# A change to a kernel

A Trainium2 kernel in raw Bass. Each change is traced through the code before it is run; then its result is given, and at the end why.

## The inputs

From the reference program:

~~~python
D_MODEL = 1024
BATCH = 1
SEQ = 256
DEPTH = 2
GRID_W = 64
CTX_LEN = 256
HEAD_DIM = 64
BLOCK = 128
WINDOW = 128
ROPE_BASE = 10000.0
NORM_EPS = 1e-6
NEG_INF = -1e30
N_BRANCH = 4
BRANCH_WIDTH = 256
RW_HEADS = 4
RW_WIDTH = RW_HEADS * HEAD_DIM
RW_DECAY_LORA = 64
RW_AAA_LORA = 64
RW_MV_LORA = 32
RW_GATE_LORA = 128
RW_GN_EPS = 64e-5
SW_HEADS = 4
SW_KV_HEADS = 2
MLA_HEADS = 4
MLA_NOPE = 64
MLA_ROPE = 32
MLA_V = 64
MLA_Q_RANK = 256
MLA_KV_RANK = 128
GA_HEADS = 4
GA_KV_HEADS = 2
D_FF = 3584
N_EXPERTS = 8
TOP_K = 2
D_FF_EXPERT = 3584
MOE_BLOCK = 128
IN_WIDTHS = (4 * RW_WIDTH,
             SW_HEADS * HEAD_DIM, SW_KV_HEADS * HEAD_DIM, SW_KV_HEADS * HEAD_DIM,
             MLA_Q_RANK, MLA_KV_RANK, MLA_ROPE,
             GA_HEADS * HEAD_DIM, GA_KV_HEADS * HEAD_DIM, GA_KV_HEADS * HEAD_DIM,
             N_BRANCH * D_MODEL)
kernel_name = 'hybrid_flow_backbone'
~~~

The reference program's inputs, by name, type and shape:

~~~text
x: float32 [1, 256, 1024]
c: float32 [1, 1024]
ctx: float32 [1, 256, 1024]
c_ctx: float32 [1024]
w_mod: float32 [2, 1024, 6144]
b_mod: float32 [2, 6144]
norm1: float32 [2, 1024]
norm2: float32 [2, 1024]
w_in: float32 [2, 1024, 6560]
w_branch: float32 [2, 4, 256, 1024]
w_out: float32 [2, 1024, 1024]
rw_mu: float32 [2, 2, 1024]
rw_w0: float32 [2, 2, 256]
rw_w1: float32 [2, 2, 256, 64]
rw_w2: float32 [2, 2, 64, 256]
rw_a0: float32 [2, 2, 256]
rw_a1: float32 [2, 2, 256, 64]
rw_a2: float32 [2, 2, 64, 256]
rw_v0: float32 [1, 256]
rw_v1: float32 [1, 256, 32]
rw_v2: float32 [1, 32, 256]
rw_g1: float32 [2, 256, 128]
rw_g2: float32 [2, 128, 256]
rw_k_k: float32 [2, 256]
rw_k_a: float32 [2, 256]
rw_r_k: float32 [2, 256]
rw_ln_w: float32 [2, 256]
rw_ln_b: float32 [2, 256]
sw_sink: float32 [2, 4]
mla_q_norm: float32 [2, 256]
mla_w_uq: float32 [2, 256, 384]
mla_kv_norm: float32 [2, 128]
mla_w_ukv: float32 [2, 128, 512]
ga_q_norm: float32 [2, 64]
ga_k_norm: float32 [2, 64]
ffn_w1: float32 [1, 1024, 3584]
ffn_w3: float32 [1, 1024, 3584]
ffn_w2: float32 [1, 3584, 1024]
moe_router: float32 [1, 1024, 8]
moe_w1: float32 [1, 8, 1024, 3584]
moe_w3: float32 [1, 8, 1024, 3584]
moe_w2: float32 [1, 8, 3584, 1024]
final_norm: float32 [1024]
~~~

## The kernel

This version passes the check below. Parts that the changes do not touch are left out, as marked.

~~~python
import numpy as np
import concourse.bass as bass
from concourse import mybir
from contextlib import ExitStack
P = 128
D = 1024
KD = D // P
CTX = 256
LAT = 256
TOK = CTX + LAT
DEPTH = 2
UW = 2048
UC = UW // KD
RING = 4
MOE_RING = 7
HALF = UW // 2
CH = 128
NCH = TOK // CH
HD = 64
EXPERTS = 8
FF = 3584
FT = FF // P
# ... lines 23 to 25 left out
AHEAD = 3
PASSES = EXPERTS + 3
MOD_UNITS = 6 * D // UC
NEG = -1e30
# ... lines 30 to 48 left out
CN = {}
_n = 0
# ... lines 51 to 57 stand in the diff
FIRST_CN = CN["ident"]
PROJ_UNITS, MERGE_UNITS, OUT_UNITS = 10, 20, 4
MIXER_UNITS = PROJ_UNITS + MERGE_UNITS + OUT_UNITS
FFN_IN_UNITS, FFN_OUT_UNITS = 2 * PAIRS, FT // 2
NORM_MOD_COUNT = 5
DENSE_UNITS = 2 * MOD_UNITS - NORM_MOD_COUNT + 2 * MIXER_UNITS + FFN_IN_UNITS + FFN_OUT_UNITS
# ... lines 64 to 76 left out
LAYER_UNITS = tuple([at - PROJ_UNITS + u for u in range(PROJ_UNITS)] + [at + len(mods) + u for u in range(rest)]
# ... lines 78 to 81 left out
HALVES = [(u, b) for units in LAYER_UNITS for u in units for b in range(2)]
LAYER_END = (2 * len(LAYER_UNITS[0]), len(HALVES))
LAYER_START = (0, LAYER_END[0])
ATT_AT, GATE_AT = 8, 2 * PROJ_UNITS
# ... lines 86 to 101 left out
QC, KC, VC, PTB = 20, 24, 28, 34
PB = (30, 31, 32, 33, 38, 39)
# ... lines 104 to 110 stand in the diff
RAW = (4, 5, 6, 7, 4, 5, 4, 5)
RAW_BEFORE = {4: 0, 5: 1, 6: 4, 7: 5}
class Shifted:
    def __init__(self, ap):
        self.ap = ap
    def __getitem__(self, key):
        rows, cols = key
# ... lines 118 to 121 left out
    def tick(self, sem, *step):
        self.count[sem.name] = self.count.get(sem.name, 0) + 1
        self.marks[step] = (sem.name, self.count[sem.name])
        return sem, 1
# ... lines 126 to 131 left out
def backbone(nc, wstream, small, vecs, consts, router, xin, out, known):
    book = Book(known)
    ALU, ACT, AX = mybir.AluOpType, mybir.ActivationFunctionType, mybir.AxisListType
    ctx = ExitStack()
    with ctx:
        def sb(name, shape, dt=F32):
            return ctx.enter_context(nc.sbuf_tensor(name, shape, dt))
        def sem(name):
            return ctx.enter_context(nc.semaphore(name))
        ring = sb("ring", [P, RING, UW])
# ... lines 142 to 144 left out
        xT = sb("xT", [P, KD, TOK])
        hT_at = nc.sbuf_base
        hT = sb("hT", [P, KD, TOK])
# ... lines 148 to 154 left out
        modT = sb("modT", [P, DEPTH, 48, 2])
        gain = sb("gain", [P, DEPTH, 2, KD, 2])
        mu0 = sb("mu0", [P, KD])
        omka = sb("omka", [P, 2])
        half = sb("half", [P, 2, 2, NCH])
# ... lines 160 to 163 left out
        u1 = sb("u1", [P, 2, 2, HD])
        uu = sb("uu", [P, 2, 2, HD])
        mx = sb("mx", [P, 4])
        nm = sb("nm", [P, 4])
# ... lines 168 to 173 stand in the diff
        unit_used = sem("unit_used")
        x_loaded, vec_loaded, const_loaded = sem("x_loaded"), sem("vec_loaded"), sem("const_loaded")
        small_loaded, router_loaded, out_stored = sem("small_loaded"), sem("router_loaded"), sem("out_stored")
        norm_mods_loaded = sem("norm_mods_loaded")
        products = sem("products")
        vectors = sem("vectors")
        scalars = sem("scalars")
        pooled = sem("pooled")
        tick = book.tick
        by_name = {s.name: s for s in (unit_used, products, vectors, scalars, pooled)}
        def done(*step):
            name, value = book.known.get(step, ("products", 1))
            return by_name[name], value
        def T(i, n=1):
            return arena[:, i, :] if n == 1 else arena[:, i:i + n, :]
        def V(name, i=0, n=1):
            return vec[:, VEC[name] + i:VEC[name] + i + n]
        def C(name, n=128, at=0):
            return cn[:, CN[name] + at:CN[name] + at + n]
        def S(name, at=0, n=128):
            return sm[:, SM[name] + at:SM[name] + at + n]
        def rows(h):
# ... lines 196 to 204 left out
        def X(d, i, j):
# ... lines 206 to 224 left out
        def q_blocks(l):
            lat = [(CTX, TOK), (CTX + P, TOK)]
# ... lines 227 to 245 left out
        def lo(l):
# ... lines 247 to 252 stand in the diff
            q, a = slice(lo(l), TOK), slice(0, TOK)
# ... lines 254 to 260 stand in the diff
        top = sb("top", [P, 2, 2])
        topd = sb("topd", [P, 2])
        over = sb("over", [P, 3, 8])
        over_f = sb("over_f", [P, 5])
        over_i = sb("over_i", [P, 5], I32)
        pass_rank, pass_gate = sb("pass_rank", [P, 2, PASSES + 1]), sb("pass_gate", [P, 2, PASSES + 1])
        ftm = T(0, 4).rearrange("p a b -> p (a b)").rearrange("p (t d) -> p t d", t=2)
        acc = T(4, 4).rearrange("p a b -> p (a b)").rearrange("p (k t) -> p k t", k=KD)
# ... lines 269 to 273 left out
        ring_low = part("weights_low", [P, RING, UW], ring_at)
        more = T(25, 12).rearrange("p a b -> p (a b)").rearrange("p (s w) -> p s w", s=MOE_RING - RING)
        more_low = part("more_weights_low", [P, MOE_RING - RING, UW], tile_at(25))
# ... lines 277 to 289 left out
        def norm_mods(part_):
# ... lines 291 to 297 stand in the diff
            return more_high[:, :] if a == 2 else wh[:, 2 * a:2 * a + 2, :].rearrange("p a w -> p (a w)")
        def half_at(j):
            u, b = HALVES[j]
# ... lines 301 to 307 left out
        ys = part("y_rows_high", [P, D], tile_at(21))
# ... lines 309 to 311 left out
        ptg = part("slot_rows", [P, LAT], tile_at(24))
# ... lines 313 to 323 left out
        def _(sp):
            sp.dma_start(vec[:], vecs).then_inc(vec_loaded, 16)
            for u in range(RING):
                if u == 1:
                    sp.dma_start(xT[:], xin).then_inc(x_loaded, 16)
                sp.dma_start(ring[:, u, :], wstream[u]).then_inc(unit_loaded[u], 16)
# ... lines 330 to 333 left out
            for u in range(RING, DENSE_UNITS):
                if u in norm_mods_at:
                    part_, room_free = norm_mods_at[u]
                    sp.wait_ge(*room_free)
# ... lines 338 to 340 left out
                sp.wait_ge(unit_used, u - RING + 1)
                if u in scratch:
                    sp.wait_ge(*done("hats", scratch[u], 1, 1))
# ... lines 344 to 350 stand in the diff
            with sp.Fori(1, EXPERTS * MOE_UNITS // MOE_RING) as i:
                for s in range(MOE_RING):
                    sp.wait_ge(moe_used, MOE_RING * i + (MOE_UNITS + s - MOE_RING + 1))
                    sp.dma_start(moe_slot(s)[0], wstream[MOE_RING * i + (DENSE_UNITS + s)]).then_inc(moe_loaded[s], 16)
            sp.wait_ge(*done("over"))
            again = sp.value_load(over_i[0:1, 0:1], min_val=0, max_val=3)
            def load(first, j, q):
                s = q % MOE_RING
                sp.wait_ge(moe_used, j * MOE_UNITS + ((EXPERTS + 1) * MOE_UNITS + q - MOE_RING + 1))
                sp.dma_start(moe_slot(s)[0], wstream[first + q]).then_inc(moe_loaded[s], 16)
# ... lines 361 to 379 left out
        def _(pe):
            def mm(o, lhsT, rhs, first=True, last=True):
                return nc.tensor.matmul(o, lhsT, rhs, start=first, stop=last)
# ... lines 383 to 386 left out
            half = [0]
# ... lines 388 to 397 left out
            def project(o, w, stage, l, cols, width=P):
                high, low = h_parts[stage]
# ... lines 400 to 426 left out
            def first_modulation():
                pe.wait_ge(*done("csil rest"))
                for n in range(EARLY_MODS + 1):
                    if n < EARLY_MODS:
                        if n >= 2:
                            pe.wait_ge(*done("mod row", 0, EARLY_ORDER[n - 2]))
# ... lines 433 to 437 left out
                    if n == 0:
                        mean_square(("n1", 0), slice(0, TOK), 4)
            def mean_square(tag, cols, b=0, some=range(KD)):
                for k in some:
                    pe.wait_ge(*done("square", tag, k))
# ... lines 443 to 454 stand in the diff
                for k in range(KD):
                    pe.wait_ge(*done("h low", stage, l, k))
                    at = slice(k * P, (k + 1) * P)
                    for b, (j, *w) in enumerate(halves):
# ... lines 459 to 951 left out
            def gate_product(l, n):
# ... lines 953 to 955 left out
                    pe.wait_ge(*done("gate", l, n - 4))
# ... lines 957 to 962 stand in the diff
                for cp in range(4):
                    for n in range(8 * cp if cp else 2, 8 * cp + 8):
                        gate_product(l, n)
                    if cp == 0:
                        pe.wait_ge(*done("head out", l, last, 1))
# ... lines 968 to 991 left out
                pair = [next_half() for _ in range(2)]
                for t, (j, *w) in enumerate(pair):
                    out_products(t, w, range(KD - 2))
                for t, (j, *w) in enumerate(pair):
                    half_done(out_products(t, w, range(KD - 2, KD)), j, "out product", l, t)
                for t in range(2, KD):
                    j, *w = next_half()
# ... lines 999 to 1010 stand in the diff
                pe.wait_ge(*done("mod", *NORM_MODS[0][-1]))
# ... lines 1012 to 1027 left out
                last = range(FT - 3, FT)
# ... lines 1029 to 1050 left out
            first_modulation()
            for l in range(DEPTH):
# ... lines 1053 to 1060 stand in the diff
                attention_in(l)
                attention(l)
                merge(l)
# ... lines 1064 to 1091 stand in the diff
                        ins = mm(bank[b][:, k * P:(k + 1) * P], ftm[:, t, (4 * b + k) * P:(4 * b + k + 1) * P],
                                 pm[:, 0, t, :], t == 0, t == 1)
# ... lines 1094 to 1100 left out
            def expert_pass(i):
                def by_unit(q, factors, low_done):
                    high, low = moe_high(q), moe_slot(q)[1]
# ... lines 1104 to 1151 left out
                            ins = nc.tensor.transpose(bank[0][:, t * P:(t + 1) * P], pm[:, 0, t, :], C("ident"))
                        ins.then_inc(*tick(e_products, "gates turned"))
                pe.wait_ge(*in_pass(i, "tokens picked"))
                for b in range(2):
                    pe.wait_ge(*(in_pass(i, "added", 3) if b else in_pass(i, "gates kept")))
                    gather_tokens(b).then_inc(*tick(e_products, "gathered", b))
                for q in range(PAIRS):
                    if q == 0:
                        pe.wait_ge(*in_pass(i - 1, "y kept", 0))
                        pe.wait_ge(*in_pass(i - 1, "y kept", 1))
# ... lines 1162 to 1164 left out
                    pe.wait_ge(*in_pass(i, "high", 2 * PAIRS + q))
                    by_unit(2 * PAIRS + q,
                            [(bank[6 + n][:], (gh[:, 2 * q + c, :], gl[:, 2 * q + c, :]),
                              slice(c * D + n * 512, c * D + n * 512 + 512), q == 0 and c == 0, q == PAIRS - 1 and c == 1)
                             for c in range(2) for n in range(2)], in_pass(i, "low", 2 * PAIRS + q))
# ... lines 1170 to 1180 stand in the diff
            pe.wait_ge(*done("over"))
# ... lines 1182 to 1186 left out
            for g in range(4):
                if g >= 2:
                    pe.wait_ge(*done("last added", g - 2))
                else:
                    pe.wait_ge(*in_pass(again + (EXPERTS - 1), "y kept", g))
# ... lines 1192 to 1199 stand in the diff
            def f(o, i, func, **kw):
                return nc.scalar.activation(o, i, func, **kw)
            def own():
                act.wait_ge(scalars, book.reached(scalars))
            def root(o, i, scale, eps, *step):
                f(o, i, ACT.Sqrt, scale=scale, bias=eps).then_inc(*tick(scalars, *step))
            def square(tag, k, cols):
# ... lines 1207 to 1213 stand in the diff
                    act.wait_ge(*done("residual", *after, k))
                    square(tag, k, cols)
                    if tag[0] == "n2" and k < KD // 2:
# ... lines 1217 to 1222 stand in the diff
            def h_high(stage, l, k, cols):
                high, _ = h_parts[stage]
                f(high[:, k, cols], hT[:, k, cols], ACT.Copy).then_inc(*tick(scalars, "h high", stage, l, k))
            def modulate(l, which, cols_of, stage=None, some=range(KD)):
                for k in some:
                    act.wait_ge(*done("x scaled", (f"n{which}", l), k))
# ... lines 1229 to 1288 left out
            act.dma_start(router_w[:], router).then_inc(router_loaded, 16)
            def first_high(q):
                act.wait_ge(moe_loaded[q], 16)
                f(moe_high(q), moe_slot(q)[0], ACT.Copy).then_inc(*tick(scalars, "first high", q))
# ... lines 1293 to 1299 stand in the diff
                act.wait_ge(*done("shift weights", l))
                def inner():
                    for n, (name, func, dst) in enumerate((("w1", ACT.Tanh, TH_), ("a1", ACT.Copy, AH_),
                                                           ("g1", ACT.Sigmoid, GH_), ("v1", ACT.Copy, VH_))[:3 + l]):
# ... lines 1304 to 1576 left out
                squares(("n2", l), cols, (l, 1), 4, at + FFN_AT, KD if l else KD // 2)
# ... lines 1578 to 1584 stand in the diff
                    def hidden_high(k):
                        act.wait_ge(*done("hidden", l, k))
                        f(hid_high[:, k % 4, :], T(k), ACT.Copy).then_inc(*tick(scalars, "hidden high", l, k))
# ... lines 1588 to 1595 left out
                    for k in range(FT):
                        weights_high(at + DOWN_AT + k + 1)
# ... lines 1598 to 1613 stand in the diff
                    f(o, src, ACT.Copy).then_inc(*tick(e_scalars, *name))
                def high(q):
                    act.wait_ge(moe_loaded[q % MOE_RING], i * (16 * MOE_UNITS // MOE_RING) + 16 * (q // MOE_RING + 1))
                    act.wait_ge(*in_pass(i, "spent", q - AHEAD))
                    f(moe_high(q), moe_slot(q)[0], ACT.Copy).then_inc(*tick(e_scalars, "high", q))
                def next_high(q):
                    act.wait_ge(moe_loaded[q], (i + 1) * (16 * MOE_UNITS // MOE_RING) + 16)
                    act.wait_ge(*in_pass(i, "spent", MOE_UNITS - AHEAD + q))
                    f(moe_high(q), moe_slot(q)[0], ACT.Copy).then_inc(*tick(e_scalars, "next high", q))
# ... lines 1623 to 1646 left out
                for q in range(AHEAD):
                    if q == AHEAD - 1:
                        act.wait_ge(*in_pass(i, "gates kept"))
                        act.wait_ge(*in_pass(i, "spent", MOE_UNITS - 1))
                        for n in range(2):
                            f(ys[:, n * 512:(n + 1) * 512], bank[6 + n][:], ACT.Copy, scale=slot_gate)\
                                .then_inc(*tick(e_scalars, "y high", n))
                    next_high(q)
                act.wait_ge(*in_pass(i, "next high", AHEAD - 1))
                f(es[:, 3:4], V("eps"), ACT.Copy)
                book.known_next[("pass", e_scalars.name)] = book.reached(e_scalars)
            for b in range(2):
                act.wait_ge(*done("first gathered", b))
                f(xh[:, 4 * b:4 * b + 4, :], bank[b][:].rearrange("p (k t) -> p k t", k=4), ACT.Copy)\
# ... lines 1661 to 1666 stand in the diff
            again = act.value_load(over_i[0:1, 0:1], min_val=0, max_val=3)
# ... lines 1668 to 1673 left out
        def _(dve):
            vx = nc.vector
            def own():
                dve.wait_ge(vectors, book.reached(vectors))
            def step(ins, *name):
                ins.then_inc(*tick(vectors, *name))
            fresh = [0]
            def chain(ins):
                fresh[0] += 1
                ins.then_inc(*tick(vectors, "chain", fresh[0]))
                own()
            def gains(l, which, pair=None):
                first, count = (0, KD) if pair is None else (2 * pair, 2)
                dve.wait_ge(*done("mod", l, (MOD_UNITS - 1 if which else EARLY_MODS - 1) if pair is None else
                                  EARLY_MODS // 2 + pair))
                sc = modT[:, l, 24 * which + 8 + first:24 * which + 8 + first + count, :]
                g = V(("norm1", "norm2")[which], KD * l + first, count).unsqueeze(2).to_broadcast([P, count, 2])
                step(vx.scalar_tensor_tensor(gain[:, l, which, first:first + count], sc, 1.0, g, ALU.add, ALU.mult),
                     "gains", l, which, first // 2)
# ... lines 1693 to 1704 stand in the diff
                for k in range(KD + 4 if stage else KD):
                    if k >= 4 and stage:
                        if early and k in (8, 10):
                            gains(0, 0, k // 2 - 2)
# ... lines 1709 to 1716 stand in the diff
                    j = split[0]
                    split[0] += 1
                    u, cols = half_at(j)
                    dve.wait_ge(*done("weights high", j))
                    step(vx.tensor_tensor(ring_low[:, u % RING, cols], ring[:, u % RING, cols],
                                          wh[:, j % 4, :].bitcast(F32), ALU.subtract), "weights low", j)
            def h_low(stage, l, k, cols):
                high, low = h_parts[stage]
                dve.wait_ge(*done("h high", stage, l, k))
# ... lines 1726 to 1734 left out
            def features(l):
                at = LAYER_START[l]
                weights_low(at + 4)
                for i, t in enumerate(IN_ORDER):
                    dve.wait_ge(*done("f0", l, t))
                    raw = T(RAW[i]).rearrange("p (s n) -> p s n", s=2)
# ... lines 1741 to 1804 left out
                    ins = vx.tensor_tensor_scan(s[:, cc], C("ones"), w[:, cc], 0.0, ALU.mult, ALU.add)
# ... lines 1806 to 1898 left out
                step(vx.tensor_tensor(FG_of[n % 2][:, 0], DD[:, 1], mask("eye64"), ALU.add), "F1", l, n)
# ... lines 1900 to 1945 left out
                step(vx.tensor_tensor(FG_of[n % 2][:, 1], DD[:, 0], mask("eye64"), ALU.add), "G1", l, n)
# ... lines 1947 to 2022 left out
            def attention(l):
                pairs = pairs_of(l)
                scale = [HD ** -0.5, 96 ** -0.5, HD ** -0.5]
# ... lines 2026 to 2055 left out
                for n in range(steps_of(l)):
# ... lines 2057 to 2061 left out
                        head_out(n - 3)
                    for k in gate_tiles_of(l, n - 1):
# ... lines 2064 to 2069 stand in the diff
                for cols, s in segs:
                    ins = vx.scalar_tensor_tensor(xT[:, t, cols], src[:, cols], modT[:, l, g0, s:s + 1], xT[:, t, cols],
                                                  ALU.mult, ALU.add)
                step(ins, "residual", l, which, t)
            def add_square(tag, k, cols):
                dve.wait_ge(*done("square", tag, k))
# ... lines 2076 to 2078 left out
            def merge(l):
# ... lines 2080 to 2110 left out
                for t in range(KD):
# ... lines 2112 to 2123 stand in the diff
            dve.wait_ge(vec_loaded, 16)
            for l in range(DEPTH):
# ... lines 2126 to 2130 left out
                scans(l)
                head_norm(l)
# ... lines 2133 to 2138 stand in the diff
                    at = LAYER_START[l]
                    weights_low(at + FFN_AT + 4)
                    def hidden_low(k):
                        dve.wait_ge(*done("hidden high", l, k))
# ... lines 2143 to 2157 left out
                    for t in range(KD):
                        dve.wait_ge(*done("down product", l, t))
                        residual(l, 2, t, bank[t])
# ... lines 2161 to 2189 stand in the diff
                                           ALU.is_equal)
                return ins
            dve.wait_ge(*done("ranks"))
            chain(vx.tensor_tensor(rank8[:], bank[6][:, 0:16].rearrange("p (t e) -> p t e", t=2), picked[:], ALU.mult))
# ... lines 2194 to 2199 stand in the diff
            for b in range(2):
                dve.wait_ge(*done("first kept", b))
# ... lines 2202 to 2204 left out
            dve.wait_ge(*done("first high", AHEAD - 1))
            dve.sem_inc(e_vectors, per_pass(e_vectors))
            dve.wait_ge(*done("top exp"))
# ... lines 2208 to 2217 left out
                chain(vx.tensor_tensor_scan(over[:, 1, :], C("ones", 8), over[:, 0, :], 0.0, ALU.mult, ALU.add))
# ... lines 2219 to 2228 left out
                chain(vx.tensor_tensor(over[:, 2, :], over[:, 2, :], C("lane8", 8), ALU.mult))
# ... lines 2230 to 2236 left out
                    ins = vx.tensor_scalar(pm[:, 1, t, :], C("iota", SLOTS), pass_rank[:, t, bass.ds(i, 1)],
                                           pass_gate[:, t, bass.ds(i, 1)], ALU.is_equal, ALU.mult)
# ... lines 2239 to 2308 left out
            for g in range(4):
                dve.wait_ge(*done("last scattered", g))
                step(add_rows(g), "last added", g)
                own()
# ... lines 2313 to 2322 stand in the diff
            rw_a0, rw_a1, rw_a2, rw_v0, rw_v1, rw_v2, rw_g1, rw_g2, rw_k_k, rw_k_a, rw_r_k, rw_ln_w, rw_ln_b,
            sw_sink, mla_q_norm, mla_w_uq, mla_kv_norm, mla_w_ukv, ga_q_norm, ga_k_norm, ffn_w1, ffn_w3, ffn_w2,
            moe_router, moe_w1, moe_w3, moe_w2, final_norm):
    stream = np.zeros((ALL_UNITS, P, UW), np.float32)
    n = 0
    def put(tiles):
        nonlocal n
        k, _, w = tiles.shape
        for b in range(2):
            stream[n].reshape(P, 2, KD, P)[:, b, :k, :max(0, min(P, w - b * P))] = tiles[:, :, b * P:b * P + P].transpose(1, 0, 2)
        n += 1
# ... lines 2334 to 2395 left out
    for l in range(DEPTH):
        def fill(name, m):
            small[l, :m.shape[0], SM[name]:SM[name] + m.shape[1]] = m
        def two(m):
# ... lines 2400 to 2422 left out
    vecs[:, VEC["sink"]:VEC["sink"] + 8] = sw_sink[:, [0, 3, 1, 2]].reshape(1, 8)
# ... lines 2424 to 2431 stand in the diff
    def put(name, m):
        cn[:m.shape[0], CN[name]:CN[name] + m.shape[1]] = m
    row, col = np.arange(P)[:, None], np.arange(P)[None, :]
# ... lines 2435 to 2438 left out
    for name, upper in (("0", True), ("1", False)):
# ... lines 2440 to 2443 left out
        put("near" + name, np.tile((strict & near)[:HD, :HD], (2, 1)) * 1.0)
        put("far" + name, np.tile((strict & ~near)[:HD, :HD], (2, 1)) * 1.0)
    put("eye64", np.tile(np.eye(HD), (2, 1)))
# ... lines 2447 to 2459 left out
    put("cos64", np.tile(np.cos(a), (4, 1)))
    put("sin64", np.tile(np.sin(a), (4, 1)))
    put("rot64", np.kron(np.eye(2), turn(HD)))
    a = angles(32)
    put("cos96", np.concatenate([np.ones((HD, LAT)), np.tile(np.cos(a), (2, 1))]))
    put("sin96", np.concatenate([np.zeros((HD, LAT)), np.tile(np.sin(a), (2, 1))]))
    m = np.zeros((96, 96))
    m[HD:, HD:] = turn(32)
    put("rot96", m)
    q = np.arange(LAT)[:, None]
    k = np.arange(LAT)[None, :]
# ... lines 2471 to 2477 stand in the diff
    return cn
def kernel(**inputs):
    import concourse.bacc as bacc
    from concourse.bass_utils import run_bass_kernel_spmd as run
    stream, small, vecs, router, xin = layouts(**{k: np.asarray(v) for k, v in inputs.items()})
# ... lines 2483 to 2493 left out
~~~

## The check

Each version is built for the chip and then run in the instruction-level simulator with its race detector on. The run must end, and the outputs must be finite and agree with the reference within bounds. A version can fail by a data race, a semaphore race, a deadlock, NaN or inf, wrong values, a read of memory that it has not written, or a refusal by the build. The simulator fills memory that was never written with NaN and refuses most reads of bytes that still belong to an earlier tile.

## Change 1, to the kernel above

~~~diff
--- before.py
+++ after.py
@@ -51,7 +51,7 @@
 for _name, _w in (("ones", 128), ("sel", 4), ("ident", 128), ("heads", 128), ("rot64", 128), ("rot96", 128), ("tri", 128),
                   ("cos64", 256), ("sin64", 256), ("cos96", 256), ("sin96", 256), ("band", 512),
                   ("strict0", 128), ("strict1", 128), ("incl0", 128), ("incl1", 128),
-                  ("near0", 64), ("near1", 64), ("far0", 64), ("far1", 64), ("eye64", 64), ("iota", 256), ("lane8", 8), ("sel8", 8)):
+                  ("near0", 64), ("near1", 64), ("far0", 64), ("far1", 64), ("eye64", 64), ("iota", 256), ("lane8", 8)):
     CN[_name] = _n
     _n += _w
 NCN = _n
@@ -104,7 +104,7 @@
 SQ = (2, 4, 5, 6, 7)
 ROPE_AT = 2
 ROWS = 43
-LOGIT_ROWS = ROWS
+TURN_BANK = (2, 7, 3, 5)
 MT, SG, MTMP = 20, 30, 38
 NSQ, NR = {"n1": 16, "n2": 30, "final": 30}, {"n1": 24, "n2": 38, "final": 38}
 IN_ORDER = (6, 7, 2, 3, 4, 5, 0, 1)
@@ -168,6 +168,7 @@
         dn = sb("dn", [P, 4])
         es = sb("es", [P, 4])
         rs = sb("rs", [P, 4])
+        token_root = sb("token_root", [P, 4])
         bank = [ctx.enter_context(nc.psum_tensor(f"bank{i}", [P, TOK], F32)) for i in range(8)]
         unit_loaded = [sem(f"unit_loaded{i}") for i in range(RING)]
         moe_loaded = [sem(f"moe_loaded{i}") for i in range(MOE_RING)]
@@ -247,6 +248,8 @@
             return 0 if l < DEPTH - 1 else CTX
         def key_only(l, name):
             return 0 if name in ("swk", "gak", "kpe", "ga_k", "mla_kv") else lo(l)
+        def token_blocks(cols):
+            return list(enumerate(range(cols.start, cols.stop, P)))
         def acc_tokens(t):
             return Shifted(acc[:, t, :])
         def attention_products(l):
@@ -254,7 +257,9 @@
             return [(CQ, P, q), (CQ + 1, P, q), (CKV, P, a), (KPE, 96, a), (GAQ, P, q), (GAQ + 1, P, q),
                     (GAK, P, a), (SWK, P, a), (SWQ, P, q), (SWQ + 1, P, q)]
         spread = T(KDIR_ + 1).rearrange("p (c n) -> p c n", c=NCH)
-        router_w = sb("router_w", [P, KD, 32])
+        router_w = sb("router_w", [P, KD, EXPERTS])
+        router_gain, router_shift = sb("router_gain", [P, KD, EXPERTS]), sb("router_shift", [P, KD, EXPERTS])
+        shift_logit = sb("shift_logit", [P, EXPERTS])
         logit, pick1, pick2 = sb("logit", [P, 2, 8]), sb("pick1", [P, 2, 8]), sb("pick2", [P, 2, 8])
         picked = sb("picked", [P, 2, 8])
         scan8, gate8, rank8 = sb("scan8", [P, 2, 8]), sb("gate8", [P, 2, 8]), sb("rank8", [P, 2, 8])
@@ -291,7 +296,8 @@
             return list(enumerate(NORM_MODS[part_])), ((5, 6, 7), (1, 2))[part_]
         def moe_slot(q):
             s = q % MOE_RING
-            return (ring[:, s, :], ring_low[:, s, :]) if s < RING else (more[:, s - RING, :], more_low[:, s - RING, :])
+            r = (DENSE_UNITS + s) % RING
+            return (ring[:, r, :], ring_low[:, r, :]) if s < RING else (more[:, s - RING, :], more_low[:, s - RING, :])
         more_high = part("more_weights_high", [P, UW], tile_at(37))
         def moe_high(q):
             a = q % AHEAD
@@ -344,7 +350,7 @@
                 sp.dma_start(ring[:, u % RING, :], wstream[u]).then_inc(unit_loaded[u % RING], 16)
             for s in range(MOE_RING):
                 if s < RING:
-                    sp.wait_ge(unit_used, DENSE_UNITS - (DENSE_UNITS - 1 - s) % RING)
+                    sp.wait_ge(unit_used, DENSE_UNITS - RING + 1 + s)
                 else:
                     sp.wait_ge(*done("root", ("n2", 1)))
                 sp.dma_start(moe_slot(s)[0], wstream[DENSE_UNITS + s]).then_inc(moe_loaded[s], 16)
@@ -443,12 +449,19 @@
                     ins = mm(bank[b][:, cols], C("ones"), T(NSQ[tag[0]] + k)[:, cols], k == 0, k == KD - 1)
                 if KD - 1 in some:
                     ins.then_inc(*tick(products, "mean square", tag))
+            def token_sums(tag, cols, b, k, first, last):
+                for t, at in token_blocks(cols):
+                    ins = nc.tensor.matmul(bank[b][:, 2 * t:2 * t + 2], T(NSQ[tag[0]] + k)[:, at:at + P], C("ones", 2),
+                                           start=first and t == 0, stop=last, skip_group_check=True)
+                return ins
             def mean_square_of_sum(tag, cols, b):
                 pe.wait_ge(*done("square added", tag, KD - 2))
-                mm(bank[b][:, cols], C("ones"), T(NSQ[tag[0]])[:, cols], True, False)
+                token_sums(tag, cols, b, 0, True, False)
                 pe.wait_ge(*done("square", tag, KD - 1))
-                mm(bank[b][:, cols], C("ones"), T(NSQ[tag[0]] + KD - 1)[:, cols], False, True)\
-                    .then_inc(*tick(products, "mean square", tag))
+                token_sums(tag, cols, b, KD - 1, False, True).then_inc(*tick(products, "mean square", tag))
+            def spread_root(tag, cols, b):
+                pe.wait_ge(*done("diagonal", tag))
+                mm(bank[b][:, cols], C("ones"), T(NR[tag[0]])[:, cols]).then_inc(*tick(products, "root spread", tag))
             def project_two(o, stage, l, *steps):
                 halves = [next_half() for _ in range(2)]
                 high, low = h_parts[stage]
@@ -957,6 +970,13 @@
                 else:
                     pe.wait_ge(*done("exp", l, len(pairs_of(l)) - 2 + n // 2, 1))
                 half_done(project(bank[n % 4][:, cols], w, "gates", l, cols), j, "gate product", l, n)
+            def raw_logits(k):
+                pe.wait_ge(*done("residual", 1, 1, k))
+                for t, at in token_blocks(slice(CTX, TOK)):
+                    ins = nc.tensor.matmul(bank[5][:, t * EXPERTS:(t + 1) * EXPERTS], xT[:, k, at:at + P], router_gain[:, k, :],
+                                           start=k == 0 and t == 0, stop=k == KD - 1, skip_group_check=True)
+                if k == KD - 1:
+                    ins.then_inc(*tick(products, "logits"))
             def merge(l):
                 cols = slice(lo(l), TOK)
                 last = len(pairs_of(l)) - 1
@@ -999,12 +1019,23 @@
                     if t >= 4:
                         pe.wait_ge(*done("residual", l, 1, t - 4))
                     half_done(out_products(t, w, range(KD)), j, "out product", l, t)
+                    if l:
+                        if t == 2:
+                            pe.wait_ge(*done("router scaled"))
+                            mm(bank[6][:, 0:KD * EXPERTS], C("ones"), router_shift[:].rearrange("p k e -> p (k e)"))\
+                                .then_inc(*tick(products, "shift logit product"))
+                        raw_logits(t - 2)
                 if l == 0:
                     pe.wait_ge(*done("merged", l, 31))
                     norm_mod_row(0, 0)
+                else:
+                    raw_logits(KD - 2)
+                    raw_logits(KD - 1)
                 mean_square_of_sum(("n2", l), cols, 4)
                 if l == 0:
                     norm_mod_row(0, 1)
+                spread_root(("n2", l), cols, 4)
+                if l == 0:
                     norm_mod_row(0, 2)
                     norm_mod_turns(0)
             def dense_ffn(l):
@@ -1053,8 +1084,9 @@
                 if l:
                     pe.wait_ge(*done("residual", l - 1, 2, 2))
                     norm_mod_row(1, 0)
-                    mean_square_of_sum(("n1", l), slice(0, TOK), 0)
+                    mean_square_of_sum(("n1", l), slice(0, TOK), 3)
                     norm_mod_row(1, 1)
+                    spread_root(("n1", l), slice(0, TOK), 3)
                     norm_mod_turns(1)
                 rwkv_in(l)
                 scans(l)
@@ -1064,28 +1096,23 @@
                 if l == 0:
                     dense_ffn(l)
             assert half[0] == len(HALVES), half
-            pe.wait_ge(router_loaded, 16)
-            for k in range(KD):
-                pe.wait_ge(*done("h", 1, 2, k))
-                g = k % 4
-                ins = mm(bank[1][32 * g:32 * g + 32, 0:LAT], router_w[:, k, :], hT[:, k, CTX:TOK], k < 4, k >= 4)
-            ins.then_inc(*tick(products, "logit rows"))
-            for i in range(4):
+            def turn_tokens(half):
                 for k in range(4):
-                    ins = nc.tensor.transpose(bank[2 + i][:, k * P:(k + 1) * P],
-                                              hT[:, i % 2 * 4 + k, CTX + i // 2 * P:CTX + (i // 2 + 1) * P], C("ident"))
-                ins.then_inc(*tick(products, "tokens turned", i))
-                if i == 0:
-                    pe.wait_ge(*done("logit rows kept"))
-                    for t in range(2):
-                        ins = mm(bank[7][:, t * 8:(t + 1) * 8], T(LOGIT_ROWS)[:, t * P:(t + 1) * P], C("sel8", 8))
-                    ins.then_inc(*tick(products, "logits"))
+                    pe.wait_ge(*done("h", 1, 2, 4 * half + k))
+                for t, at in token_blocks(slice(CTX, TOK)):
+                    i = 2 * t + half
+                    for k in range(4):
+                        ins = nc.tensor.transpose(bank[TURN_BANK[i]][:, k * P:(k + 1) * P], hT[:, 4 * half + k, at:at + P],
+                                                  C("ident"))
+                    ins.then_inc(*tick(products, "tokens turned", i))
+            turn_tokens(0)
             pe.wait_ge(*done("picks"))
             mm(bank[6][:, 0:8], C("tri"), picked[:, 0, :])
             mm(bank[6][:, 8:16], C("ones"), picked[:, 0, :], True, False)
             mm(bank[6][:, 8:16], C("tri"), picked[:, 1, :], False, True)
             mm(bank[6][:, 16:24], C("ones"), picked[:, 0, :], True, False)
             mm(bank[6][:, 16:24], C("ones"), picked[:, 1, :], False, True).then_inc(*tick(products, "ranks"))
+            turn_tokens(1)
             def gather_tokens(b):
                 for k in range(4):
                     for t in range(2):
@@ -1170,11 +1197,18 @@
                     if q == 0:
                         turn_hidden(PAIRS - 1)
                 book.known_next[("pass", e_products.name)] = book.reached(e_products)
+            def final_sums(some):
+                for k in some:
+                    pe.wait_ge(*done("square", ("final",), k))
+                    ins = token_sums(("final",), slice(CTX, TOK), 2, k, k == 0, k == KD - 1)
+                if KD - 1 in some:
+                    ins.then_inc(*tick(products, "mean square", ("final",)))
             pe.sem_inc(e_products, per_pass(e_products))
             pe.sem_inc(moe_used, MOE_UNITS)
-            pe.wait_ge(*done("tokens kept", 3))
             pe.wait_ge(*done("first picked"))
             for b in range(2):
+                for t in range(2):
+                    pe.wait_ge(*done("tokens kept", 2 * t + b))
                 gather_tokens(b).then_inc(*tick(products, "first gathered", b))
             with pe.Fori(0, EXPERTS) as i:
                 expert_pass(i)
@@ -1192,8 +1226,9 @@
                     pe.wait_ge(*in_pass(again + (EXPERTS - 1), "gathered low", g))
                 scatter_rows(g).then_inc(*tick(products, "last scattered", g))
                 if g >= 1:
-                    mean_square(("final",), slice(CTX, TOK), 2, range(2 * g - 2, 2 * g))
-            mean_square(("final",), slice(CTX, TOK), 2, range(6, 8))
+                    final_sums(range(2 * g - 2, 2 * g))
+            final_sums(range(6, 8))
+            spread_root(("final",), slice(CTX, TOK), 2)
         @block.scalar
         def _(act):
             act.dma_start(cn[:, 0:FIRST_CN], consts[:, 0:FIRST_CN]).then_inc(const_loaded, 16)
@@ -1207,7 +1242,12 @@
                 f(T(NSQ[tag[0]] + k)[:, cols], xT[:, k, cols], ACT.Square).then_inc(*tick(scalars, "square", tag, k))
             def rms_root(tag, cols, b):
                 act.wait_ge(*done("mean square", tag))
-                root(T(NR[tag[0]])[:, cols], bank[b][:, cols], 1.0 / D, V("eps"), "root", tag)
+                if tag == ("n1", 0):
+                    root(T(NR[tag[0]])[:, cols], bank[b][:, cols], 1.0 / D, V("eps"), "root", tag)
+                else:
+                    n = len(token_blocks(cols))
+                    root(token_root[:, 0:n], bank[b][:, 0:2 * n].rearrange("p (t c) -> p t c", c=2)[:, :, 0], 1.0 / D,
+                         V("eps"), "root", tag)
             def squares(tag, cols, after, b=0, first_weights=None, begin=KD):
                 f(nm[:, 3:4], V("eps"), ACT.Sqrt)
                 for k in range(KD):
@@ -1217,6 +1257,9 @@
                         weights_high(LAYER_START[tag[1]] + OUT_AT + k + 5)
                     if k >= begin:
                         weights_high(first_weights + k - begin + 1)
+                    if tag == ("n2", 1) and k == KD - 3:
+                        act.wait_ge(*done("used", len(HALVES) - 3))
+                        first_high(0)
                 if tag[0] == "n1":
                     weights_high(first_weights + 2)
                 rms_root(tag, cols, b)
@@ -1293,7 +1336,7 @@
             for l in range(DEPTH):
                 at, end = LAYER_START[l], LAYER_END[l]
                 if l == 1:
-                    squares(("n1", l), slice(0, TOK), (0, 2), 0, at, KD - 1)
+                    squares(("n1", l), slice(0, TOK), (0, 2), 3, at, KD - 1)
                     take_norm_mods(1)
                     modulate(l, 1, both, "rwkv")
                 weights_high(at + 4)
@@ -1578,7 +1621,8 @@
                 if l == 0:
                     take_norm_mods(0)
                 if l:
-                    first_high(0)
+                    act.wait_ge(*done("used", len(HALVES) - 1))
+                    first_high(1)
                 modulate(l, 2, both if l == 0 else both[1:], "ffn" if l == 0 else None)
                 if l == 0:
                     weights_high(at + FFN_AT + 4)
@@ -1598,16 +1642,11 @@
                         if k >= 4:
                             act.wait_ge(*done("used", at + DOWN_AT + k - 4))
                             hidden_high(k)
-            act.wait_ge(*done("logit rows"))
-            f(T(LOGIT_ROWS)[:, 0:LAT], bank[1][:, 0:LAT], ACT.Copy).then_inc(*tick(scalars, "logit rows kept"))
-            for i in range(4):
+            for i in (0, 2, 1, 3):
                 act.wait_ge(*done("tokens turned", i))
-                f(ftm[:, i // 2, i % 2 * 512:i % 2 * 512 + 512], bank[2 + i][:], ACT.Copy)\
+                f(ftm[:, i // 2, i % 2 * 512:i % 2 * 512 + 512], bank[TURN_BANK[i]][:], ACT.Copy)\
                     .then_inc(*tick(scalars, "tokens kept", i))
-            for q in range(1, AHEAD):
-                first_high(q)
-            act.wait_ge(*done("top two"))
-            f(topd[:], topd[:], ACT.Exp).then_inc(*tick(scalars, "top exp"))
+            first_high(AHEAD - 1)
             def expert_pass(i):
                 def keep(o, src, after, *name):
                     act.wait_ge(*in_pass(i, *after))
@@ -1661,6 +1700,8 @@
                     .then_inc(*tick(scalars, "first kept", b))
             own()
             act.sem_inc(e_scalars, per_pass(e_scalars))
+            act.wait_ge(*done("top two"))
+            f(topd[:], topd[:], ACT.Exp).then_inc(*tick(scalars, "top exp"))
             with act.Fori(0, EXPERTS) as i:
                 expert_pass(i)
             act.wait_ge(*done("over"))
@@ -1693,12 +1734,63 @@
                 if pair is None:
                     for other in range(1, KD // 2):
                         book.same(("gains", l, which, 0), ("gains", l, which, other))
+            def diagonal(tag, cols):
+                n = len(token_blocks(cols))
+                dve.wait_ge(*done("root", tag))
+                chain(vx.reciprocal(token_root[:, 0:n], token_root[:, 0:n]))
+                step(vx.tensor_tensor(T(NR[tag[0]])[:, cols].rearrange("p (t j) -> p t j", t=n),
+                                      C("ident").unsqueeze(1).to_broadcast([P, n, P]),
+                                      token_root[:, 0:n].unsqueeze(2).to_broadcast([P, n, P]), ALU.mult), "diagonal", tag)
+            def logits():
+                dve.wait_ge(*done("logits"))
+                for t in range(2):
+                    ins = vx.scalar_tensor_tensor(logit[:, t, :], bank[5][:, t * EXPERTS:(t + 1) * EXPERTS],
+                                                  token_root[:, t:t + 1], shift_logit[:], ALU.mult, ALU.add)
+                chain(ins)
+            def pick_largest(n):
+                pick = (pick1, pick2)[n]
+                chain(vx.reduce_max(top[:, n, :], logit[:], AX.X))
+                chain(vx.tensor_tensor(pick[:], logit[:], top[:, n, :].unsqueeze(2).to_broadcast([P, 2, 8]), ALU.is_equal))
+            def count_equal(n):
+                pick = (pick1, pick2)[n]
+                for t in range(2):
+                    ins = vx.tensor_tensor_scan(scan8[:, t, :], C("ones", 8), pick[:, t, :], 0.0, ALU.mult, ALU.add)
+                chain(ins)
+            def keep_first(n):
+                pick = (pick1, pick2)[n]
+                chain(vx.scalar_tensor_tensor(pick[:], scan8[:], 1.5, pick[:], ALU.is_lt, ALU.mult))
+            def route_beside(k):
+                if k == 1:
+                    count_equal(0)
+                if k == 2:
+                    keep_first(0)
+                    chain(vx.scalar_tensor_tensor(logit[:], pick1[:], NEG, logit[:], ALU.mult, ALU.add))
+                if k == 3:
+                    pick_largest(1)
+                if k == 4:
+                    count_equal(1)
+                    keep_first(1)
+                if k == 5:
+                    step(vx.tensor_tensor(picked[:], pick1[:], pick2[:], ALU.add), "picks")
+                    step(vx.tensor_tensor(topd[:], top[:, 1, :], top[:, 0, :], ALU.subtract), "top two")
             def scale_x(tag, cols, l=None, stage=None):
                 if tag == ("n2", 1):
-                    vx.memset(acc[:, 6:8, :], 0.0)
-                dve.wait_ge(*done("root", tag))
-                chain(vx.reciprocal(T(NR[tag[0]])[:, cols], T(NR[tag[0]])[:, cols]))
+                    vx.memset(pass_rank[:], -1.0)
+                    vx.memset(pass_gate[:], 0.0)
+                    vx.memset(over_f[:], 0.0)
+                    vx.memset(ys[:, :].bitcast(F32), 0.0)
                 early = tag == ("n1", 0)
+                if early:
+                    dve.wait_ge(*done("root", tag))
+                    scale = T(NR["n1"])
+                    chain(vx.reciprocal(scale[:, cols], scale[:, cols]))
+                else:
+                    diagonal(tag, cols)
+                    if tag == ("n2", 1):
+                        logits()
+                        pick_largest(0)
+                    scale = bank[{"n1": 3, "n2": 4}[tag[0]]]
+                    dve.wait_ge(*done("root spread", tag))
                 if early:
                     gains(0, 0, 0)
                     gains(0, 0, 1)
@@ -1709,8 +1801,10 @@
                             if k == 10:
                                 weights_low(1)
                         h_low(stage, l, k - 4, slice(0, TOK))
+                    if tag == ("n2", 1):
+                        route_beside(k)
                     if k < KD:
-                        step(vx.tensor_tensor(hT[:, k, cols], xT[:, k, cols], T(NR[tag[0]])[:, cols], ALU.mult), "x scaled", tag, k)
+                        step(vx.tensor_tensor(hT[:, k, cols], xT[:, k, cols], scale[:, cols], ALU.mult), "x scaled", tag, k)
             split = [0]
             def weights_low(upto):
                 while split[0] < upto:
@@ -2064,6 +2158,16 @@
                         h_low("gates", l, k, slice(lo(l), TOK))
                     if GATE_AT < weights_due(l, n):
                         weights_low(LAYER_START[l] + min(weights_due(l, n), GATE_AT + 4))
+            def rest(q):
+                raw, low = moe_slot(q)
+                return vx.tensor_tensor(low, raw, moe_high(q).bitcast(F32), ALU.subtract)
+            def scaled_router():
+                dve.wait_ge(router_loaded, 16)
+                own()
+                shape = [P, KD, EXPERTS]
+                vx.tensor_tensor(router_gain[:], router_w[:], gain[:, 1, 1, :, 0:1].to_broadcast(shape), ALU.mult)
+                step(vx.tensor_tensor(router_shift[:], router_w[:], modT[:, 1, 24:24 + KD, 0:1].to_broadcast(shape), ALU.mult),
+                     "router scaled")
             def residual(l, which, t, src):
                 g0 = (2, 5)[which - 1] * 8 + t
                 segs = [(slice(0, CTX), 1), (slice(CTX, TOK), 0)][(0 if lo(l) == 0 else 1):]
@@ -2112,12 +2216,20 @@
                     dve.wait_ge(*done("out product", l, t))
                     residual(l, 1, t, bank[t % 4])
                     if l and t == 3:
+                        dve.wait_ge(*done("shift logit product"))
+                        step(vx.reduce_sum(shift_logit[:], bank[6][:, 0:KD * EXPERTS].rearrange("p (k e) -> p e k", k=KD),
+                                           AX.X), "shift logit")
+                    if l and t == 3:
                         vx.memset(yl[:, :].bitcast(F32), 0.0)
-                    if l and 4 <= t < 7:
-                        vx.memset(acc[:, 2 * t - 8:2 * t - 6, :], 0.0)
+                    if l and t in (1, 2, 4, 5):
+                        at = {1: 0, 2: 2, 4: 4, 5: 6}[t]
+                        vx.memset(acc[:, at:at + 2, :], 0.0)
                     if t >= 2:
                         add_square(("n2", l), t - 1, cols)
                     weights_low(min(at + OUT_AT + t + 5, at + OUT_AT + KD))
+                    if l and t == KD - 2:
+                        dve.wait_ge(*done("first high", 0))
+                        rest(0)
                     if l == 0 and t >= KD // 2:
                         weights_low(at + FFN_AT + t - KD // 2 + 1)
             step(vx.memset(csil[:, :, 2:32], 0.0), "csil rest")
@@ -2133,6 +2245,8 @@
                 attention_prep(l)
                 attention(l)
                 gains(l, 1)
+                if l:
+                    scaled_router()
                 merge(l)
                 scale_x(("n2", l), slice(lo(l), TOK), l, None if l else "ffn")
                 if l == 0:
@@ -2161,29 +2275,6 @@
                         if t >= 2:
                             add_square(("n1", 1), t - 1, slice(0, TOK))
                     weights_low(LAYER_START[1] + 2)
-            def rest(q):
-                raw, low = moe_slot(q)
-                return vx.tensor_tensor(low, raw, moe_high(q).bitcast(F32), ALU.subtract)
-            dve.wait_ge(*done("first high", 0))
-            rest(0)
-            dve.wait_ge(*done("logits"))
-            chain(vx.tensor_copy(logit[:], bank[7][:, 0:16].rearrange("p (t e) -> p t e", t=2)))
-            for n, pick in enumerate((pick1, pick2)):
-                chain(vx.reduce_max(top[:, n, :], logit[:], AX.X))
-                chain(vx.tensor_tensor(pick[:], logit[:], top[:, n, :].unsqueeze(2).to_broadcast([P, 2, 8]), ALU.is_equal))
-                for t in range(2):
-                    ins = vx.tensor_tensor_scan(scan8[:, t, :], C("ones", 8), pick[:, t, :], 0.0, ALU.mult, ALU.add)
-                chain(ins)
-                chain(vx.scalar_tensor_tensor(pick[:], scan8[:], 1.5, pick[:], ALU.is_lt, ALU.mult))
-                if n == 0:
-                    chain(vx.scalar_tensor_tensor(logit[:], pick[:], NEG, logit[:], ALU.mult, ALU.add))
-            step(vx.tensor_tensor(topd[:], top[:, 1, :], top[:, 0, :], ALU.subtract), "top two")
-            step(vx.tensor_tensor(picked[:], pick1[:], pick2[:], ALU.add), "picks")
-            vx.memset(ys[:, :].bitcast(F32), 0.0)
-            vx.memset(ptg[:, :].bitcast(F32), 0.0)
-            vx.memset(pass_rank[:], -1.0)
-            vx.memset(pass_gate[:], 0.0)
-            chain(vx.memset(over_f[:], 0.0))
             def pick_tokens(e):
                 for t in range(2):
                     ins = vx.tensor_scalar(pm[:, 0, t, :], C("iota", SLOTS), pass_rank[:, t, bass.ds(e, 1)], None,
@@ -2194,6 +2285,7 @@
             chain(vx.tensor_scalar(rank8[:], rank8[:], 1.0, None, ALU.subtract))
             chain(vx.tensor_copy(pass_rank[:, :, 0:EXPERTS], rank8[:]))
             step(pick_tokens(0), "first picked")
+            vx.memset(ptg[:, :].bitcast(F32), 0.0)
             for q in range(1, AHEAD - 1):
                 dve.wait_ge(*done("first high", q))
                 rest(q)
@@ -2313,10 +2405,10 @@
                 for t in (2 * g, 2 * g + 1):
                     residual(1, 2, t, acc_tokens(t))
             lat = slice(CTX, TOK)
-            dve.wait_ge(*done("root", ("final",)))
-            chain(vx.reciprocal(T(NR["final"])[:, lat], T(NR["final"])[:, lat]))
+            diagonal(("final",), lat)
+            dve.wait_ge(*done("root spread", ("final",)))
             for k in range(KD):
-                step(vx.scalar_tensor_tensor(hT[:, k, lat], xT[:, k, lat], V("final", k), T(NR["final"])[:, lat],
+                step(vx.scalar_tensor_tensor(hT[:, k, lat], xT[:, k, lat], V("final", k), bank[2][:, lat],
                                              ALU.mult, ALU.mult), "final", k)
     return {**book.marks, **book.known_next}
 def layouts(x, ctx, c, c_ctx, w_mod, b_mod, norm1, norm2, w_in, w_branch, w_out, rw_mu, rw_w0, rw_w1, rw_w2,
@@ -2424,8 +2516,7 @@
     vecs[:, VEC["eps"]], vecs[:, VEC["eps_kk"]], vecs[:, VEC["eps_gn"]] = 1e-6, 1e-12, 64e-5
     tokens = np.concatenate([ctx[0], x[0]], 0)
     xin = np.ascontiguousarray(tokens.reshape(TOK, KD, P).transpose(2, 1, 0))
-    router = np.zeros((P, KD, 32), np.float32)
-    router[:, :, :EXPERTS] = moe_router[0].reshape(KD, P, EXPERTS).transpose(1, 0, 2)
+    router = np.ascontiguousarray(moe_router[0].reshape(KD, P, EXPERTS).transpose(1, 0, 2))
     return stream, small, vecs, router, xin
 def constants():
     cn = np.zeros((P, NCN), np.float32)
@@ -2471,7 +2562,6 @@
     band = np.where(np.abs(q - k) <= 128, 0.0, NEG)
     put("band", np.concatenate([band[:P], band[P:]], 1))
     put("iota", np.tile(np.arange(256.0), (P, 1)))
-    put("sel8", (row % 32 == np.arange(8)[None, :]) * 1.0)
     put("lane8", np.tile(np.arange(8.0), (P, 1)))
     place = np.arange(4)[None, :]
     put("sel", ((row % 32 == place % 2) & (row // 32 % 2 == place // 2)) * 1.0)
~~~

### Trace

1. Hunks in order.
- Constants: `sel8` dropped. `LOGIT_ROWS` becomes `TURN_BANK = (2, 7, 3, 5)`.
- SBUF: `token_root` [P,4]; `router_w` narrowed to 8 columns; `router_gain`, `router_shift`, `shift_logit` added.
- `moe_slot`: ring slot `(DENSE_UNITS + s) % RING`; the SP wait becomes `DENSE_UNITS - RING + 1 + s`.
- PE: `token_sums` (2 columns per token block), `spread_root`, `raw_logits` in bank 5, shift product in bank 6, layer 1 `n1` moved from bank 0 to bank 3, `turn_tokens` in halves, gather waits split, `final_sums` in bank 2.
- ACT: root into `token_root`; `first_high(0)` at square 5, `first_high(1)` after `squares`, `first_high(2)` later; kept order 0,2,1,3; `top exp` after `sem_inc`.
- DVE: `diagonal`, `logits`, routing beside the scaling; scale read from PSUM; memsets moved; `scaled_router`; `rest(0)` at t=6.
- Host: router layout [P,KD,8], `sel8` gone.

2. Space: `router_w` falls from 1024 to 256 bytes per partition. Added are 256 + 256 + 32 + 16 bytes; `sel8` frees 32. The sum shrinks.

3. Ring mapping. MOD_UNITS = 6·1024/256 = 24, PAIRS = 14, so DENSE_UNITS = 48 − 5 + 2 + ... must be added with care: the source has `- NORM_MOD_COUNT + 2 * MIXER_UNITS`, and the "+ 2" belongs to the product.

4. Corrected sum: 48 − 5 + 68 + 28 + 14 = 153, and 153 % 4 = 1. Expert slots s=0..3 use ring 1,2,3,0. Dense units 149,150,151,152 sit in 1,2,3,0. The wait for s is 153−4+1+s = 150+s, which is unit 149+s consumed. Each load waits for exactly the last user of its ring slot. The loads shown all go through `moe_slot`.

5. Does `first_high(0)` overwrite live high halves? `moe_high(0)` is `wh[:, 0:2]`, and halves use `j % 4`. Layer 0 has 34+42 = 76 units and layer 1 has 34, so 220 halves. Halves 216,217 lie in slots 0,1 and 218,219 in 2,3. `done("used", len(HALVES) - 3)` is half 217; `first_high(1)` waits for 219. Both are right.

6. Deadlock around it? ACT at k=5 needs residual 5, half 217 used (out product 5) and `moe_loaded[0]` (unit 149 used, out products 0 and 1). DVE waits for `first high 0` only at t=6, after residual 6 is issued. PE at t=6 needs residual 2. At t=2 it needs `router scaled`, issued before `merge(l)`; DVE's t=3 wait for `shift logit product` is met by PE at t=2. No cycle.

7. `token_sums` values: lhsT is the squares [d, 128 tokens], rhs is ones [d,2], so out is [tokens,2] at columns 2t:2t+2. In `mean_square_of_sum` only k=0, t=0 has `start`; it clears the whole bank, so t=1..3 overwrite on clear bits, and the second call adds. The Trainium skill's PSUM page says exactly this of one first matmul with disjoint columns. ACT reads column 0 of each pair, all written.

8. `diagonal`: `token_root` is reciprocated with `chain`, then identity times the per-partition value. Ones times that matrix gives root_j on every partition. `spread_root` rewrites the bank ACT read; it waits on `diagonal`, which waited on `root`, so the read is ordered before the write. Then DVE waits on `root spread`. The scaling has one PSUM input (bank) and one SBUF input (`xT`), which is legal.

9. Could PE write the scale's bank while DVE still scales? Layer 1 `n2` in bank 4: the turns use 2,3,7,5, ranks 6, and gathered tokens are later read from 0 and 1; bank 4 is untouched. For layer 1 `n1` in bank 3 and layer 0 `n2` in bank 4, only the first projection group can run during scaling, since `h_low(4)` follows the last `x scaled`. Those banks are in left-out lines. The row banks are (1,2) and (5,6,7), clear of 3 and 4.
Bank 3 was a down-product bank; `square added` at KD−2 follows residual 3 on DVE.

10. `raw_logits`: `start` only at k=0,t=0, in bank 5; no other shown matmul enters bank 5 before k=7. Each k waits for `residual`, and `xT` is final there. DVE reads it after `logits`; transpose i=3 enters bank 5 only after `picks`, later on DVE. The out products contract over merged tiles, so bank 5 and 6 readers of the merge should be finished; the exact waits are left out.

11. Logit algebra: h = x·root·gain + shift. `router_gain` uses gain[1,1,:,0], the latent column as in `residual`. Shift is modT 24:32; the 24·which+8 scale base confirms it. Ones times `router_shift` gives [P,64] as (k e); reducing over k yields the shift. `own()` covers `gains`; `router_loaded` is waited for. The result equals the old logits up to fp32 rounding.

12. Routing order: pick 0 before the loop; count at k=1; keep and mask at k=2; largest at 3; count, keep at 4; sum and difference at 5. Each dependent result is chained. All indices k are reached, since the loop runs 0..7.

13. Removed waits: the old router loop waited for all eight `h`. Now `turn_tokens(half)` waits for its own four. i=2t+half goes to banks 2,3 then 7,5; ACT takes 0,2,1,3 in the same order. Banks 2,3 last held out products 6,7, read before scaling. Gather b needs tiles of half b: kept b and 2+b, as waited.

14. Memsets. `acc` is T4..T7. T4 to T6 were already cleared while later out products ran; T7 now at t=5 is new. Does an out product read T7? The merged operands' tiles are not fully shown; `MT` is 20 and up. `ys` at tiles 21,22 is cleared after out product 7 completes, so PE reads are over. `ptg` is cleared after `first picked` but before `rest(1)`; the lines before `sem_inc(e_vectors...)` are partly left out, and a later ticked DVE instruction in FIFO order would cover it.

15. `more_high` covers tiles 37 to 40, including T(38), the diagonal. PE's read of it precedes `root spread`, then `x scaled`, then ACT's `first_high(2)`: ordered. The SP loads into tiles 25 to 36 wait for `root`, after PE's reads of square tile 30.

16. Moved `top exp`: ACT waits for `top two`, issued at k=5; DVE waits for `top exp` after its own `sem_inc`. ACT's gathered tokens need `first picked`, which is earlier on DVE. No cycle.

17. Final: `final_sums` keeps bank 2, starts once at k=0; `spread_root` writes columns 256:512 after the root was read. The last multiply has one PSUM input.

18. Weighing: no shown line leads to a fault. The riskiest new access is DVE reading bank 3 or 4 as the scale while PE begins projecting; the h-low lag limits this to the first group, and for layer 1 `n2` `TURN_BANK` closes it. The early T7 clear is second. The forecast is a pass.

Verdict before the run: it passes the check (chance of passing: 77 in 100).

### Result

The version failed with a data race.

~~~text
RaceCondition: Single-core race (core 0)
READ(weights_high_50) without proper synchronization with prior op WRITE(weights_high_50) which is Activation instruction #1207, but this READ is only synchronized with Activation instructions through #1205.
Prior Instruction I-18963 : ACT Activation wait:S[unit_used]>=150 out=[dt.float32r@weights_high_50_set+1024:[[4096, 128], [1, 1024]]] in=[dt.float32@ring_set+7168:[[8192, 128], [1, 1024]], 0, 1, 0] func=ActivationFunctionType.Copy  update:S[scalars]++1
Current Instruction I-13993 :  PE Matmult wait:S[vectors]>=1390 out=[dt.float32@bank1_set+256:[[512, 128], [1, 256]]] in=[dt.float32r@m_high_63_set+256:[[4096, 128], [1, 256]], dt.float32r@weights_high_50_set+1024:[[4096, 128], [1, 128]]] start_tensor_calc=True stop_tensor_calc=False tile_size=(128, 128) tile_position=(0, 0) 
~~~

## Trying a fix

PE's matmul reads `weights_high` at +1024 into bank 1: out product 5, half 217. ACT's #1207 writes that half from ring slot 3, upper half, unit 151. PE's waits reach only #1205, likely through residual 1. The missing link is "weights low" 217. In DVE's `merge`, the change writes `at = {1: 0, 2: 2, 4: 4, 5: 6}[t]`, overwriting the layer's start. From t=1, `weights_low(min(at + OUT_AT + t + 5, at + OUT_AT + KD))` gets a bound far below `split[0]` and issues nothing, so halves 217 to 219 get no low part and no mark; `done` then falls back to ("products", 1), already met. The repair must leave `at` alone: a separate name for the tile offset restores every bound. The other new uses of `at` are local to their own functions.

~~~diff
--- before.py
+++ after.py
@@ -2223,6 +2223,6 @@
                         vx.memset(yl[:, :].bitcast(F32), 0.0)
                     if l and t in (1, 2, 4, 5):
-                        at = {1: 0, 2: 2, 4: 4, 5: 6}[t]
-                        vx.memset(acc[:, at:at + 2, :], 0.0)
+                        cleared = {1: 0, 2: 2, 4: 4, 5: 6}[t]
+                        vx.memset(acc[:, cleared:cleared + 2, :], 0.0)
                     if t >= 2:
                         add_square(("n2", l), t - 1, cols)
~~~

With `at` intact, t=1, 2 and 3 issue the low parts of halves 217, 218 and 219, each after its high part, so PE's waits have real marks again. No buffer, wait or tick is added beyond those three restored ticks. The first fault may have hidden others: the earlier clears of tiles 4 to 7 against left-out readers, the scale read from bank 3 or 4, and the first expert high part. The printed waits cover what is visible, so a pass is likelier. Chance of passing: 80 in 100.

The patched version passed the check.

The pass confirms that keeping `at` intact removes the race and that the earlier `acc` clears, unchanged in time, raise no report; the patched version was not run on a chip. The patch cures the fault, adds no order of its own and gives up nothing of the change. Besides the three ticks, it brings back DVE's three waits for `weights high`, which the try did not count. PE's wait on "weights low" stands in left-out lines; the pass agrees with it, since the patch changes nothing but the name. That PE reaches #1205 through residual 1 was a guess, which the pass does not settle. No other printed place needs mending.

## Why change 1 failed

The rule is in the code and the message: a cross-engine read must be ordered behind the write. Before the change `at` stayed 152, so each split was issued, and PE's order behind ACT's copy came through DVE's split of it. A chip would be harmed: PE may read old high weights, and the low parts of three halves are never computed (not run).

The trace in hindsight. Step 14 is where it went wrong. It took up the `acc` memsets but checked only tiles, never quoting `at = {1: 0, 2: 2, 4: 4, 5: 6}[t]`. It did not ask whether the assigned name was read again later in the same loop. Running t=0 and t=1 with 152 and then 0 shows the split stopping after half 216. The default in `done` shows why no deadlock follows.

Step 14 also names only T7's clear as new. All four moved: T4 from t=4 to t=1, T5 from 5 to 2, T6 from 6 to 4, and T7 out of `scale_x` to t=5. The patched version keeps those times and passes.

Step 5 examined just this slot reuse, halves 216 to 219, but only for `first_high`, not for the splits that PE depends on. Step 18 therefore named the wrong riskiest places, and its claim that no shown line leads to a fault was false: the assignment to `at` and the later `weights_low` call are both printed.

To carry over. When an added line assigns a name inside a long function, look for later reads of that name in the loop and run their arithmetic with the new value. Where a missing step falls back to a default wait, a skipped producer can show up as a race rather than a hang.
